# A change to a kernel

A Trainium2 kernel in Tile. Each change is traced through the code before it is run; then its result is given, and at the end why.

## The inputs

From the reference program:

~~~python
D_MODEL = 1024
BATCH = 1
SEQ = 1024
DEPTH = 1
PLE_DIM = 256
HEAD_DIM = 64
RWKV_HEADS = 8
RWKV_DIM = RWKV_HEADS * HEAD_DIM
DECAY_LORA = 64
ICLR_LORA = 64
GATE_LORA = 128
GN_EPS = 64e-5
ATTN_GROUPS = ((128, 1), (512, 4), (2048, 16))
HEADS_PER_GROUP = 4
ATTN_HEADS = HEADS_PER_GROUP * len(ATTN_GROUPS)
ATTN_DIM = ATTN_HEADS * HEAD_DIM
ATTN_OUT_DIM = HEADS_PER_GROUP * HEAD_DIM
BAND_BLOCK = 128
ROPE_THETA = 10000.0
NEG_INF = -1e30
D_FF = 2816
RMS_EPS = 1e-6
N_BRANCHES = 2
RWKV_COLS = 3 * RWKV_DIM + DECAY_LORA + ICLR_LORA + GATE_LORA
ATTN_COLS = 3 * ATTN_DIM
GATE_COLS = N_BRANCHES * D_MODEL
IN_COLS = RWKV_COLS + ATTN_COLS + GATE_COLS
kernel_name = 'hybrid_rwkv7_dilated_attn_macaron_block'
_first_inputs = setup_inputs
_narrow_inputs = setup_inputs
~~~

The reference program's inputs, by name, type and shape:

~~~text
x: float32 [1, 1024, 1024]
p: float32 [1, 1, 1024, 256]
positions: int32 [1, 1024]
ffn1_norm: float32 [1, 1024]
ffn1_w_gate: float32 [1, 1024, 2816]
ffn1_w_up: float32 [1, 1024, 2816]
ffn1_w_down: float32 [1, 2816, 1024]
mix_norm: float32 [1, 1024]
w_in: float32 [1, 1024, 6144]
rwkv_mu: float32 [1, 1792]
rwkv_w0: float32 [1, 512]
rwkv_w2: float32 [1, 64, 512]
rwkv_a0: float32 [1, 512]
rwkv_a2: float32 [1, 64, 512]
rwkv_g2: float32 [1, 128, 512]
rwkv_k_k: float32 [1, 512]
rwkv_k_a: float32 [1, 512]
rwkv_r_k: float32 [1, 8, 64]
rwkv_gn_w: float32 [1, 512]
rwkv_gn_b: float32 [1, 512]
q_norm: float32 [1, 64]
k_norm: float32 [1, 64]
w_br_rwkv: float32 [1, 512, 1024]
w_br_attn: float32 [1, 256, 1024]
w_out: float32 [1, 1024, 1024]
ffn2_norm: float32 [1, 1024]
ffn2_w_gate: float32 [1, 1024, 2816]
ffn2_w_up: float32 [1, 1024, 2816]
ffn2_w_down: float32 [1, 2816, 1024]
ple_norm: float32 [1, 1024]
ple_w_gate: float32 [1, 1024, 1024]
ple_w_proj: float32 [1, 256, 1024]
~~~

## The kernel

This version passes the check below. Parts that the changes do not touch are left out, as marked.

~~~python
from contextlib import ExitStack
import numpy as np
import concourse.bass as bass
import concourse.tile as tile
from concourse import mybir
from concourse._compat import with_exitstack
F32 = mybir.dt.float32
F32R = mybir.dt.float32r
I32 = mybir.dt.int32
AF = mybir.ActivationFunctionType
ALU = mybir.AluOpType
AX = mybir.AxisListType
PSUM = bass.MemoryType.PSUM
DRAM = bass.MemoryType.DRAM
P = 128
# ... lines 16 to 18 left out
KB = 8
FF = 2816
NFB = FF // P
HALF = 512
# ... lines 23 to 84 left out
def weave(streams, until, burst=0.9):
# ... lines 86 to 92 left out
    while streams and not until():
# ... lines 94 to 97 left out
        dense = [e for e in ok if e[0] == "F"]
        small_ok = [e for e in ok if e[0] != "F"]
# ... lines 100 to 121 left out
        if r[0]:
            hist.append((now, now + r[0], 1.0 if pick[0] == "F" else r[3] if len(r) > 3 else 0.3))
# ... lines 124 to 126 left out
        if pick[0] == "F":
# ... lines 128 to 131 left out
class K:
    def __init__(self, ctx, tc, a):
# ... lines 134 to 137 left out
        self.dp = ctx.enter_context(tc.tile_pool(name="dp", bufs=1, space=DRAM))
# ... lines 139 to 146 left out
    def t(self, pool, shape, tag, dt=F32, bufs=None):
        kw = {} if bufs is None else {"bufs": bufs}
        return pool.tile(shape, dt, tag=tag, name=self.nm(tag), **kw)
# ... lines 150 to 184 left out
    def split(self, dst, src, lo_eng=None, hi_scale=None):
        nc = self.nc
        nc.scalar.activation(dst[:, 0], src, AF.Copy)
        (lo_eng or nc.vector).tensor_tensor(out=dst[:, 1], in0=src, in1=dst[:, 0].bitcast(F32), op=ALU.subtract)
    def wchunk(self, src, kdim, pool=None, tag="wsp", bufs=3):
# ... lines 190 to 193 left out
        sp = self.t(pool or self.wp, [P, 2, 1024], tag, dt=F32R, bufs=bufs)
        self.split(sp[:, :, :n], st[:, :n], lo_eng=nc.gpsimd)
# ... lines 196 to 201 left out
    def norm_sq(self, x, i, sp, junk=None):
# ... lines 203 to 218 left out
    def form(self, F, n, q):
        if n in F:
            return F[n][q]
        hp, fb = F["pools"]
        pool, tag = {1: (fb, "f1%d"), 2: (hp, "h%d0"), 3: (hp, "h%d1"), 4: (hp, "h%d0"), 5: (hp, "h%d1"), 6: (fb, "f6%d"),
                     7: (fb, "f7%d")}[n]
        F[n] = [self.t(pool, [P, 2, HALF], tag % (b + (4 if n in (4, 5) else 0)), dt=F32R) for b in range(4)]
        return F[n][q]
    def f32_slot(self, F, tag, shape):
        return self.t(F["pools"][1], shape, tag)
    def xnorm(self, x, hf, ss, sp, out):
# ... lines 230 to 233 left out
        for i in range(4):
# ... lines 235 to 239 left out
            xn.append(xt)
        return xn
    def ntrans(self, xn, kb, pp, ps=None):
# ... lines 243 to 247 left out
    def forms_0(self, F, xn, gcol, nq, pp):
        V, A = self.nc.vector, self.nc.scalar
        F["B21"] = [self.f32_slot(F, f"f6{2 + q2}", [P, 2, HALF]) for q2 in range(2)]
        for q in range(4):
# ... lines 252 to 254 left out
            f = self.form(F, 2, q)
# ... lines 256 to 258 left out
            b21 = F["B21"][q // 2][:, q % 2]
# ... lines 260 to 263 left out
            self.split(self.form(F, 4, q), t)
            yield
    def forms_1(self, F, xn, gcol, fw, sp, pp):
        V, A, G = self.nc.vector, self.nc.scalar, self.nc.gpsimd
        b12, b11, b22, b21 = [], [], [], F["B21"]
        for q2 in range(2):
            b11.append(self.t(sp, [P, 2, HALF], "act", bufs=3))
            for q in range(2):
                f = F[2][2 * q2 + q]
                G.tensor_tensor(out=b11[q2][:, q], in0=f[:, 0].bitcast(F32), in1=f[:, 1].bitcast(F32), op=ALU.add)
        for q in range(4):
            g1, g2 = self.col(gcol, q), self.col(gcol, 4 + q)
            if q % 2 == 0:
                b12.append(self.t(self.wp, [P, 1024], "wst", bufs=2).rearrange("p (q f) -> p q f", q=2))
                b22.append(self.f32_slot(F, f"f6{q // 2}", [P, 2, HALF]))
# ... lines 279 to 284 left out
        def put(n, op, l, r):
            nonlocal flip
            for q2 in range(2):
# ... lines 288 to 292 left out
                for q in range(2):
                    flip = not flip
                    self.split(self.form(F, n, 2 * q2 + q), t[:, q], lo_eng=V if flip else G)
# ... lines 296 to 305 left out
    def st_raw(self, w, p, wr):
        R = self.t(wr, [P, 4, HALF], "wr", bufs=2)
# ... lines 308 to 331 left out
    def st_pre_ops(self, Rs, nq):
        G = self.nc.gpsimd
        out = []
        for R, tag in zip(Rs, ("nta", "ntb")):
# ... lines 336 to 338 left out
            self.split(X[:, :, 0], R[:, 3], lo_eng=G)
            self.split(X[:, :, 1], t, lo_eng=G)
            out.append({4: (X, 0), 2: (X, 1)})
        return out
    def ffn_up(self, wg, wu, F, R0, ops0, wr, nq, fw, sp, pp, actD, wd, forms):
        nc = self.nc
        V, A, G = nc.vector, nc.scalar, nc.gpsimd
# ... lines 346 to 348 left out
        def state(w, acts):
            s = S()
            s.gate, s.act, s.done, s.first = w == 0, acts, {}, acts is None
            return s
        def use(s, f, ts, v, eng):
            a = s.act[f][:, ts]
            if s.gate:
# ... lines 356 to 362 left out
        def mul(s, n, op):
# ... lines 364 to 366 left out
            self.st_mm(ps, op[n], F[n], True, True)
            return ps
        def mul_new(n2):
            items = []
            for s, n, op in n2:
                s.done[n] = self.gbank() if n == 2 else bank(n)
                items.append((s.done[n], op[n], F[n]))
            self.st_mm_new(items)
        def temp(s, tag):
            if not s.gate:
# ... lines 377 to 386 left out
        def M1(s, op):
# ... lines 388 to 390 left out
            E = V if s.first else G
# ... lines 392 to 429 left out
        def both(n):
            X = self.st_slot()
            if n == 3:
                for c in range(2):
                    self.split(X[:, :, c], R0[c][:, 0], lo_eng=G)
            else:
# ... lines 436 to 438 left out
                self.split(X, t, lo_eng=G)
# ... lines 440 to 458 left out
        def raw(i):
            if i < len(ms):
                p, w = ms[i]
                R[2 * p + w] = self.st_raw((wg, wu)[w], p, wr)
        def x3(r):
            X = self.st_slot()
            self.split(X, r[:, 0:4:3], lo_eng=G)
            return {3: (X, 0), 4: (X, 1)}
        def x4(r):
# ... lines 468 to 470 left out
            self.split(X[:, :, 0], t, lo_eng=G)
            return {1: (X, 0)}
        def x1(r):
# ... lines 474 to 476 left out
            self.split(X, t, lo_eng=G)
            return {5: (X, 0), 2: (X, 1)}
        def x2(r):
# ... lines 480 to 482 left out
            self.split(X, t, lo_eng=G)
# ... lines 484 to 492 left out
        for i, (p, w) in enumerate(ms):
            nop = {}
            nr = R.get(2 * p + w + 1)
            def nxt(f):
                if nr is not None:
                    nop.update(f(nr))
                elif f in (x3, x1):
                    step = 0 if f is x3 else 1
                    last[2][step] = self.down_forms0(last, step, F["pools"][0], nq)
# ... lines 502 to 517 left out
            if i == len(ms) - 2:
                last = self.down_first(actD, wd, wr)
# ... lines 520 to 523 left out
    def down_first(self, actD, wd, wr):
        b, a = (self.t(wr, [P, 4, HALF], "wr", bufs=2) for _ in range(2))
# ... lines 526 to 528 left out
    def down_aform(self, hp, n=None):
        self.nform = self.nform + 1 if n is None else n
        return self.t(hp, [P, 2, HALF], f"h{self.nform % 8}0", dt=F32R)
    def down_forms_53(self, hp, s, a, b, fives):
        V = self.nc.vector
        W = self.st_slot()
        V.tensor_tensor(out=s, in0=a[0], in1=a[1], op=ALU.add)
        X5, X3 = self.down_aform(hp, fives), self.down_aform(hp)
        self.split(X5, s)
        self.split(X3, a[0])
        V.tensor_tensor(out=b[0], in0=b[0], in1=b[1], op=ALU.subtract)
        self.split(W, b[2], lo_eng=self.nc.gpsimd)
        return {5: (X5, W[:, :, 1]), 3: (X3, W[:, :, 0])}
    def down_forms0(self, first, p, hp, nq):
        b, a, _ = first
        return self.down_forms_53(hp, self.t(nq, [P, HALF], ("nta", "ntb")[p]), (a[:, 2 * p], a[:, 2 * p + 1]),
                                  (b[:, 2 * p], b[:, 2 * p + 1], b[:, 2 * p:2 * p + 2]), 4 if p == 0 else None)
    def ffn_down(self, x, load_x, actD, wd, wr, hp, sp, pp, gcol, first, hT, hook, preload):
        nc = self.nc
        V, A, G = nc.vector, nc.scalar, nc.gpsimd
# ... lines 549 to 551 left out
        per = [2, 2, 2, 4, 2]
        aa, bb = {}, {}
        def load_a(th, par, t):
            m = 2 if (th, par) == (1, 1) else 4
            n = min(m, NP - m * t)
            if m == 2:
                d = self.t(hp, [P, 2, HALF], f"h{t}1")
            else:
                d = self.t(sp, [P, 4, HALF], "a2" if th != par else "a1", bufs=3)
            o = 2 * m * t + par
            nc.sync.dma_start(d[:, :n], actD[o:o + 2 * n - 1:2, :, th * HALF:(th + 1) * HALF].rearrange("c p f -> p c f"))
            for q in range(n):
                aa[th, par, m * t + q] = d[:, q]
        def load_b(g, b):
            p0 = per[g] * b
            n = min(per[g], NP - p0)
            R = self.t(wr, [P, 4, HALF], "wr", bufs=2)
# ... lines 569 to 577 left out
            if g == 1:
                W = self.t(self.wp, [P, 1024], "wst", bufs=2).rearrange("p (q n) -> p q n", q=2)
# ... lines 580 to 599 left out
        def add(eng, out, l, r, op=ALU.add):
            eng.tensor_tensor(out=out, in0=l, in1=r, op=op)
        def forms(g, p):
            a11, a12, a21, a22 = (aa.get((th, par, p)) for th in range(2) for par in range(2))
            b = bb[p]
            ws = lambda: self.t(sp, [P, HALF], "ws", bufs=2)
            if g == 0:
                return self.down_forms_53(hp, ws(), (a11, a12), b, None)
            W = self.st_slot()
            if g == 1:
                s = ws()
                add(V, s, a11, a22)
                X1, X4 = self.down_aform(hp), self.down_aform(hp)
                self.split(X1, s)
                self.split(X4, a22)
                add(V, b[0], b[0], b[3], ALU.subtract)
                add(V, b[1], b[1], b[3])
                self.split(W, b[2], lo_eng=G)
# ... lines 618 to 629 left out
            self.split(W[:, :, 0], s)
            self.split(W[:, :, 1], t, lo_eng=G)
# ... lines 632 to 634 left out
        def drain(n, i, ps):
            for th, c, sg in dest[n]:
                xs = x[4 * th + i][:, c * HALF:(c + 1) * HALF]
# ... lines 638 to 656 left out
        for s, (g, p) in enumerate(steps):
# ... lines 658 to 673 left out
            if g == 3:
                if p == 0:
                    xt = [self.t(hp, [P, D], f"h{6 + q}1") for q in range(2)] + [self.t(sp, [P, D], f"x{q}n") for q in "ab"]
                    xn = self.xnorm(x, 0, self.ss, sp, lambda i: xt[i])
                elif 2 <= p < 10:
                    hT[p - 2][0] = self.half(hp, p - 2, 0)
# ... lines 680 to 684 left out
    def rwkv(self, hT, sp, pp, filler):
# ... lines 686 to 709 left out
        def zblock(blk, W, hf, dst):
            ps = self.gbank()
            for kb in range(KB):
                self.mm3(ps, (W[:, 0, kb], W[:, 1, kb]), self.hs(hT, kb, hf * HALF, HALF), kb == 0, kb == KB - 1)
                if kb < KB - 1:
# ... lines 715 to 729 left out
        def zw(blk):
            return self.wchunk(w_in[:, blk * P:(blk + 1) * P].rearrange("(k p) n -> p k n", p=P), KB)
# ... lines 732 to 737 left out
        for hf in range(2):
# ... lines 739 to 753 left out
        def zstage(u):
# ... lines 755 to 761 left out
            for x in (1, 0, 2):
                W = zw(4 * x + hb)
# ... lines 764 to 790 left out
        weave([["B", sb()], ["C", sc()], ["A", sa()], ["F", sz()]] + filler, lambda: ("c", len(units) - 1) in done, BURST)
        return yT
    def wkv_a(self, env, hb, hf, u):
        nc = self.nc
        V, A, G, PE = nc.vector, nc.scalar, nc.gpsimd, nc.tensor
        ident = self.ident
        sp, pp, c = env["sp"], env["pp"], env["c"]
        lora, wl, hw0, ka2, rki, smask = (env[n] for n in ("lora", "wl", "hw0", "ka2", "rki", "smask"))
        fs = slice(hb * P, (hb + 1) * P)
        hsl = slice(hf * HALF, (hf + 1) * HALF)
# ... lines 801 to 804 left out
        PE.matmul(ps, lhsT=wl[0:64, fs], rhs=lora[0:64, hsl], start=True, stop=True)
        PE.matmul(ps2, lhsT=wl[64:128, fs], rhs=lora[64:128, hsl], start=True, stop=True)
        sg = self.t(sp, [P, 8, 65], "sg")
        G.memset(sg[:, :, 0:1], 0.0)
# ... lines 809 to 831 left out
        G.tensor_tensor(out=k, in0=k, in1=f, op=ALU.mult)
# ... lines 833 to 846 left out
        G.tensor_tensor(out=QR[:, :, 2:4], in0=p2(r), in1=Pe2[:, :, :, 1:65], op=ALU.mult)
# ... lines 848 to 889 left out
        G.memset(XT, 0.0)
        G.memset(XT.rearrange("p a b -> p (a b)")[:, 0:256:17], 1.0)
# ... lines 892 to 911 left out
        G.tensor_tensor(out=rk, in0=r, in1=k, op=ALU.mult)
# ... lines 913 to 938 left out
        G.memset(TT, 0.0)
# ... lines 940 to 945 left out
    def wkv_b(self, env, hb, hf, u):
        nc = self.nc
        V, A, G, PE = nc.vector, nc.scalar, nc.gpsimd, nc.tensor
        ident = self.ident
        sp, pp = env["sp"], env["pp"]
# ... lines 951 to 954 left out
        hsl = slice(hf * HALF, (hf + 1) * HALF)
# ... lines 956 to 1020 left out
        G.memset(N1[:, :, 16:32], 0.0)
# ... lines 1022 to 1041 left out
        if hf == 0:
            G.memset(S[:, 0], 0.0)
# ... lines 1044 to 1076 left out
    def wkv_c(self, env, hb, hf, u):
        nc = self.nc
        V, A, G, PE = nc.vector, nc.scalar, nc.gpsimd, nc.tensor
        ident = self.ident
        sp, pp = env["sp"], env["pp"]
# ... lines 1082 to 1085 left out
        hsl = slice(hf * HALF, (hf + 1) * HALF)
        vr = (slice(0, 64), slice(64, 128))
        gs = self.t(sp, [P, HALF], "gsl", bufs=1)
        nc.sync.dma_start(gs.rearrange("p (i f) -> p i f", i=4), gD[hsl, fs].rearrange("(i p) f -> p i f", p=P))
# ... lines 1090 to 1112 left out
        G.tensor_tensor(out=i4(yc), in0=i4(yc), in1=gn[:, 0:1].to_broadcast([P, 4, P]), op=ALU.mult)
        G.tensor_tensor(out=i4(yc), in0=i4(yc), in1=gn[:, 1:2].to_broadcast([P, 4, P]), op=ALU.add)
        for e in range(2):
            G.tensor_tensor(out=hs_(sq)[vr[e]], in0=UV[vr[e], :, e].rearrange("p i (h s) -> p i h s", h=2),
                            in1=bc(bon)[vr[e]], op=ALU.mult)
        G.tensor_tensor(out=yc, in0=yc, in1=sq, op=ALU.add)
# ... lines 1119 to 1125 left out
        nc.sync.dma_start(yT[hb, :, hsl], yo)
        yield 0.43, 0
    def gate_w(self, b, *to):
        c0 = GATE0 + b * P
        return self.wchunk(self.a["w_in"][:, c0:c0 + P].rearrange("(k p) n -> p k n", p=P), KB, *to)
    def gate(self, hT, W, b, hf, gD, st, more):
        ps = self.gbank()
        for kb in range(KB):
            self.mm3(ps, (W[:, 0, kb], W[:, 1, kb]), self.hs(hT, kb, hf * HALF, HALF), kb == 0, kb == KB - 1)
            if kb < KB - 1:
# ... lines 1136 to 1139 left out
    def gates(self, hT, sp, gD, blocks):
        for b in blocks:
            W = self.gate_w(b)
            for hf in range(2):
                st = self.t(sp, [P, HALF], "gst2", bufs=2)
                yield from self.gate(hT, W, b, hf, gD, st, hf == 0)
    def rope(self, sp, ta, tb):
        nc, a = self.nc, self.a
        V, A = nc.vector, nc.scalar
# ... lines 1149 to 1199 left out
    def qkv_tile(self, hT, W, tok, dst, more):
        ps = self.gbank(256)
        for kb in range(KB):
# ... lines 1203 to 1205 left out
            self.mm3(ps, (t[:, 0, tk], t[:, 1, tk]), (w[:, 0, kb % 4], w[:, 1, kb % 4]), kb == 0, kb == KB - 1)
            if kb % 2 and kb < KB - 1:
# ... lines 1208 to 1210 left out
    def qkv_first(self, hT, sp, rawD):
        for x in range(3):
            W = self.qkv_weights(0, x)
# ... lines 1214 to 1218 left out
    def qkv_gemm(self, hT, sp, sp1, env, vD):
        done = env["done"]
        for g in range(1, NG):
            for x in range(2):
                yield lambda: g == 1 and x == 0 or ("post", g - 1 + x, 1 - x, 1) in done
                W = self.qkv_weights(g, x)
# ... lines 1225 to 1231 left out
            W = self.qkv_weights(g, 2)
            if g == 1:
                vt = env["v"][g] = self.t(sp1, [P, NT, 256], "vt", bufs=2)
# ... lines 1235 to 1243 left out
            if g == 2:
                yield lambda: ("core", 0) in done
                vt = env["v"][g] = self.t(sp1, [P, NT, 256], "vt", bufs=2)
# ... lines 1247 to 1250 left out
    def qk_post(self, sp, sp1, pp, rawD, env):
        nc = self.nc
        V, A, G, PE = nc.vector, nc.scalar, nc.gpsimd, nc.tensor
        done = env["done"]
        for g in range(NG):
            yield lambda: g < 2 or ("core", g - 2) in done
            tr = [self.t(sp, [P, 2, T], f"qkT{qk}", bufs=2) for qk in range(2)]
            for n in range(4):
                qk, hf = (n % 2, n // 2) if g == 0 else (n // 2, n % 2)
                Ct, St = self.rt[qk]
                if g == 0:
                    raw = self.t(sp1, [P, T], f"ot{n % 2}").rearrange("p (i h d) -> p i h d", i=4, h=4)
# ... lines 1263 to 1273 left out
                G.tensor_tensor(out=t1, in0=raw, in1=bc(Ct, 0, 64), op=ALU.mult)
# ... lines 1275 to 1304 left out
    def unperm(self, dst, src, g, b):
        A = self.nc.scalar
# ... lines 1307 to 1316 left out
    def attn_core(self, sp, sp1, pp, cm, oD, stD, env):
        nc = self.nc
        V, A, G, PE = nc.vector, nc.scalar, nc.gpsimd, nc.tensor
        done = env["done"]
        for g in range(NG):
# ... lines 1322 to 1352 left out
            for j in range(NT):
# ... lines 1354 to 1363 left out
                yield 0.86 * nk, 0
                if j + 1 < NT:
                    if j == 3:
                        yield lambda: have(1)
                    scores(j + 1)
                    yield 0.43 * nks[j + 1], 0.3
                yield lambda: g == 0 or ("v", g, j) in done
                vt = env["v"][g]
                if j % 4 == 0:
                    po = [self.t(pp, [P, 4, P], "po", bufs=2) for _ in range(2)]
                for pr in range(2):
                    for h in range(2):
                        for kt in range(nk):
                            PE.matmul(po[pr][64 * h:64 * h + 64, j % 4],
                                      lhsT=vt[:, k0 // P + kt, (2 * pr + h) * 64:(2 * pr + h) * 64 + 64],
                                      rhs=PT[:, kt, 2 * pr + h], start=(kt == 0), stop=(kt == nk - 1))
                if j == 3:
                    ot = [self.t(sp1, [P, T], f"ot{pr}") for pr in range(2)]
                if j % 4 == 3:
                    for pr in range(2):
                        self.unperm(ot[pr], po[pr].rearrange("p j f -> p (j f)"), g, j // 4)
                yield 0.43 * nk, 1.0
            for pr in range(2):
                nc.sync.dma_start(oD[g, pr], ot[pr])
            for w in range(2):
                row = self.t(sp, [P, 4, 2 * P], "S", bufs=2)[0:4].rearrange("p h f -> p (h f)")
                for b in range(2):
                    pt = self.t(pp, [P, 4, P], "pt", bufs=2)
                    for q in range(4):
                        PE.transpose(pt[0:4, q], st[:, w, 4 * b + q], self.ident)
                    self.unperm(row, pt[0:4].rearrange("p j f -> p (j f)"), g, b)
                nc.sync.dma_start(stD[2 * g + w], row)
                yield 1.7, 0
            done.add(("core", g))
    def attn_combine(self, sp, oD, stD, fD, dst, out):
        nc = self.nc
        V, A, G = nc.vector, nc.scalar, nc.gpsimd
        ml = self.t(sp, [32, 6, P], "ml")
        nc.sync.dma_start(ml, stD.rearrange("w h (j f) -> (h j) w f", f=P))
        os_ = {}
        def load_o(hf, pr):
            o = os_[hf, pr] = self.t(sp, [P, 3, HALF], "ob", bufs=2)
            nc.sync.dma_start(o, oD[:, pr, :, hf * HALF:(hf + 1) * HALF].rearrange("g p f -> p g f"))
        load_o(0, 0)
        load_o(0, 1)
        m = [ml[:, 2 * g] for g in range(3)]
        l = [ml[:, 2 * g + 1] for g in range(3)]
        M = self.t(sp, [32, P], "cM")
        V.tensor_tensor(out=M, in0=m[0], in1=m[1], op=ALU.max)
        V.tensor_tensor(out=M, in0=M, in1=m[2], op=ALU.max)
        e = self.t(sp, [32, 3, P], "ce")
        for g in range(3):
            V.tensor_tensor(out=e[:, g], in0=m[g], in1=M, op=ALU.subtract)
        A.activation(e, e, AF.Exp)
        den = self.t(sp, [32, 3, P], "cden")
        for g in range(3):
            V.tensor_tensor(out=den[:, g], in0=e[:, g], in1=l[g], op=ALU.mult)
        V.tensor_tensor(out=M, in0=den[:, 0], in1=den[:, 1], op=ALU.add)
        V.tensor_tensor(out=M, in0=M, in1=den[:, 2], op=ALU.add)
        V.reciprocal(M, M)
        V.tensor_tensor(out=e, in0=e, in1=M[:, None].to_broadcast([32, 3, P]), op=ALU.mult)
        nc.sync.dma_start(fD.rearrange("g h (j f) -> (h j) g f", f=P), e)
        yield 0, 10
        for hf in range(2):
            hsl = slice(hf * HALF, (hf + 1) * HALF)
            for pr in range(2):
                if hf:
                    load_o(hf, pr)
                fb = self.t(sp, [P, 3, HALF], "fb", bufs=2)
                for h in range(2):
                    nc.sync.dma_start(fb[64 * h:64 * h + 64], fD[:, 2 * pr + h, hsl].partition_broadcast(64))
                o = os_[hf, pr]
                V.tensor_tensor(out=o[:, 0:2], in0=o[:, 0:2], in1=fb[:, 0:2], op=ALU.mult)
                G.tensor_tensor(out=o[:, 2], in0=o[:, 2], in1=fb[:, 2], op=ALU.mult)
                V.tensor_tensor(out=o[:, 0], in0=o[:, 0], in1=o[:, 1], op=ALU.add)
                V.tensor_tensor(out=o[:, 0], in0=o[:, 0], in1=o[:, 2], op=ALU.add)
                self.split(dst[pr][:, :, hsl], o[:, 0])
                yield 0, 4
            out["ya", hf] = True
    def branch_r(self, h2, yT, gateD, mx, out, ready):
# ... lines 1444 to 1450 stand in the diff
            nc.sync.dma_start(st, yT[hb])
            yr.append([self.half(h2, hb, hf) for hf in range(2)])
            for hf in range(2):
# ... lines 1454 to 1461 stand in the diff
                nc.sync.dma_start(th, gateD[b, :, hf * HALF:(hf + 1) * HALF])
                ps = self.gbank()
                for kb in range(4):
                    self.mm3(ps, (w[:, 0, kb], w[:, 1, kb]), self.hs(yr, kb, hf * HALF, HALF), kb == 0, kb == 3)
                    if kb < 3:
                        yield 0.65, 0, True
                nc.vector.scalar_tensor_tensor(out=rp[b // 2][hf][:, b % 2], in0=th, scalar=1.0, in1=ps, op0=ALU.add,
# ... lines 1469 to 1475 stand in the diff
        mT = out["mT"] = [[None, None] for _ in range(KB)]
        wa = [self.wchunk(a["w_br_attn"][:, q * 512:(q + 1) * 512].rearrange("(k p) n -> p k n", p=P), 2)
              for q in range(2)]
        for hf in range(2):
# ... lines 1480 to 1495 stand in the diff
        out["merged"] = True
    def half(self, h2, b, hf):
        return self.t(h2, [P, 2, HALF], f"h{b}{hf}", dt=F32R)
    def wcol(self, w, n, q, *to):
        return self.wchunk(w[q * 256:(q + 1) * 256, n * HALF:(n + 1) * HALF].rearrange("(k p) n -> p k n", p=P), 2, *to)
    def out_proj(self, mT, x, W, sp, pp, ready):
        nc = self.nc
        w_out = self.a["w_out"]
        W = [W, []]
        for n in range(2):
            ns = slice(n * HALF, (n + 1) * HALF)
            for i in range(NT):
                ps = self.t(pp, [P, HALF], "dn", bufs=3)
                for kb in range(KB):
                    w = W[n][kb // 2][:, :, kb % 2]
                    self.mm3(ps, self.hs(mT, kb, i * P, P), (w[:, 0], w[:, 1]), kb == 0, kb == KB - 1)
                nc.vector.scalar_tensor_tensor(out=x[i][:, ns], in0=ps, scalar=0.5, in1=x[i][:, ns], op0=ALU.mult,
                                               op1=ALU.add)
                if n == 0 and 1 <= i < 4:
                    W[1].append(self.wcol(w_out, 1, i - 1))
                elif n == 0 and i == NT - 1:
                    W[1].append(self.wcol(w_out, 1, 3, sp, "wo", 4))
                if n == 1:
                    ready(i)
    def ple_proj(self, sp, pp):
        nc, a = self.nc, self.a
        ppD = self.t(self.dp, [T, D], "ppD")
        pn = []
        for hf in range(2):
            t = self.t(sp, [P, 4, 256], "pn", bufs=2)
            nc.sync.dma_start(t, a["p"][hf * HALF:(hf + 1) * HALF].rearrange("(i p) f -> p i f", p=P))
            pn.append(t)
        Wp = [self.wchunk(a["ple_w_proj"][:, n * HALF:(n + 1) * HALF].rearrange("(k p) n -> p k n", p=P), 2)
              for n in range(2)]
        pT = self.t(sp, [P, 2, 2, T], "pT", dt=F32R)
        for hf in range(2):
            for kb in range(2):
                ps = self.t(pp, [P, HALF], "tr", bufs=3)
                for i in range(4):
                    nc.tensor.transpose(ps[:, i * P:(i + 1) * P], pn[hf][:, i, kb * P:(kb + 1) * P], self.ident)
                self.split(pT[:, kb, :, hf * HALF:(hf + 1) * HALF], ps)
        yield ppD
        for i in range(NT):
            ts_ = slice(i * P, (i + 1) * P)
            st = self.t(sp, [P, D], "pst", bufs=2)
            for n in range(2):
                ps = self.t(pp, [P, HALF], "dn", bufs=3)
                for kb in range(2):
                    self.mm3(ps, (pT[:, kb, 0, ts_], pT[:, kb, 1, ts_]), (Wp[n][:, 0, kb], Wp[n][:, 1, kb]), kb == 0, kb == 1)
                if n:
                    nc.vector.tensor_copy(st[:, n * HALF:(n + 1) * HALF], ps)
                else:
                    nc.scalar.activation(st[:, n * HALF:(n + 1) * HALF], ps, AF.Copy)
            nc.scalar.dma_start(ppD[ts_], st)
            if i >= 3:
                yield
    def ple(self, hT, x, ppD, out, W, xn, hp, wr, sp, pp):
        nc = self.nc
        V, A = nc.vector, nc.scalar
        W = {0: W}
        for n in range(2):
            ns = slice(n * HALF, (n + 1) * HALF)
            for i in range(NT):
                ts_ = slice(i * P, (i + 1) * P)
                pw = self.t(sp, [P, HALF], "x%sn" % "ab"[i % 2])
                nc.scalar.dma_start(pw, ppD[ts_, ns])
                ps = self.t(pp, [P, HALF], "dn", bufs=6)
                for kb in range(KB):
                    if n == 0 and i == 3:
                        hT[kb][1] = self.half(hp, kb, 1)
                        self.norm_kb(xn, kb, PC_NP, hT[kb][1], self.gbank())
                    w = W[n][kb // 2][:, :, kb % 2]
                    self.mm3(ps, self.hs(hT, kb, i * P, P), (w[:, 0], w[:, 1]), kb == 0, kb == KB - 1)
                sg = self.t(sp, [P, HALF], "ws", bufs=2)
                A.activation(sg, ps, AF.Sigmoid)
                V.tensor_tensor(out=sg, in0=sg, in1=pw, op=ALU.mult)
                V.tensor_tensor(out=sg, in0=sg, in1=x[i][:, ns], op=ALU.add)
                nc.sync.dma_start(out[ts_, ns], sg)
                if n == 0 and i == 2:
                    W[1] = [self.wcol(self.a["ple_w_gate"], 1, q, *((wr, "wr", 2) if q == 3 else ())) for q in range(4)]
    def mixer(self, hT, D_, gates0, hp, mx):
        nc = self.nc
        done = set()
        gates = self.gates(hT, mx, D_["gate"], range(gates0, 16))
        def fill():
            yield from take(gates, max(NFIRST - gates0, 0) * 16)
            yield from self.qkv_first(hT, mx, D_["raw"])
            done.add("raw0")
            yield from gates
            done.add("gates")
        filler = [["F", fill()]]
        with self.pool("rsp") as sp, self.pool("rpp", space=PSUM) as pp:
            D_["y"] = self.rwkv(hT, sp, pp, filler)
        with self.pool("as1") as sp1, self.pool("as2", side="right") as sp, self.pool("app", space=PSUM) as pp:
            cm = self.consts(sp, "cst_a")
            self.rt = []
            for qk in range(2):
                tt = [self.t(sp, [P, NT, 64], f"rope{qk}{w}") for w in range(2)]
                for w in range(2):
                    nc.scalar.dma_start(tt[w], self.ropeD[qk, w])
                self.rt.append(tt)
            env = dict(done=done, raw={}, qk={}, v={}, mx=mx)
            weave(filler, lambda: "raw0" in done)
            vt = self.t(sp1, [P, NT, 256], "vt", bufs=2)
            nc.scalar.dma_start(vt, D_["raw"][2])
            env["v"][0] = vt
            out = {}
            br = ["F", self.branch_r(hp, D_["y"], D_["gate"], mx, out, lambda: "gemm" in done and "gates" in done)]
            weave([["B", self.attn_core(sp, sp1, pp, cm, D_["o"], D_["st"], env)],
                   ["C", self.qk_post(sp, sp1, pp, D_["raw"], env)],
# ... lines 1606 to 1612 stand in the diff
                   ["F", self.merge_a(ya, h2, D_["gate"], sp1, out, op)], br], lambda: "merged" in out)
        return out["mT"]
@with_exitstack
def kernel_body(ctx, tc, a, out):
    nc = tc.nc
    k = K(ctx, tc, a)
    k.setup()
    xD = [k.t(k.dp, [T, D], f"xD{q}") for q in range(2)]
    actD = [k.t(k.dp, [NFB, P, T], f"actD{q}") for q in range(2)]
    def x_slots(fb):
        return [k.t(fb, [P, D], f"f7{i}") for i in range(4)] + [k.t(fb, [P, D], f"f1{i}") for i in range(4)]
    def rows(i):
        return slice(i * P, (i + 1) * P)
    wrs, nqs, ops = ExitStack(), ExitStack(), ExitStack()
    wr = wrs.enter_context(k.pool("wr"))
    hps = ExitStack()
    hp = hps.enter_context(k.pool("hp", side="right"))
    with k.pool("fb", side="right") as fb, k.pool("f1p", space=PSUM) as pp, k.pool("nq") as nq:
        F = {"pools": (hp, fb)}
        x = x_slots(fb)
        wg, wu = a["ffn1_w_gate"], a["ffn1_w_up"]
        with k.pool("p0") as sp:
            pg = k.ple_proj(sp, pp)
            ppD = next(pg)
            for i in range(NT):
                nc.sync.dma_start(x[i], a["x"][rows(i)])
            k.setup_params(sp, pp)
            for i in range(4):
                k.norm_sq(x, i, nq)
            s0 = k.ss
            next(pg, None)
            R0 = [k.st_raw(w, 0, wr) for w in (wg, wu)]
            xn = k.xnorm(x, 0, s0, nq, lambda i: x[i])
            for i in range(4, NT):
                k.norm_sq(x, i, nq)
            xn1 = k.xnorm(x, 1, k.ss, nq, lambda i: x[4 + i])
            for _ in k.forms_0(F, xn, PC_N1, nq, pp):
                next(pg, None)
            ops0 = k.st_pre_ops(R0, nq)
            run_all(pg)
        with k.pool("fw") as fw, k.pool("fu") as sp:
            raws = k.ffn_up(wg, wu, F, R0, ops0, wr, nq, fw, sp, pp, actD[0], a["ffn1_w_down"], k.forms_1(F, xn1, PC_N1, fw, sp, pp))
    D_ = {n: k.t(k.dp, s, n) for n, s in (
        ("gate", [16, P, T]), ("raw", [3, P, NT, 256]), ("o", [NG, 2, P, T]), ("st", [2 * NG, 4, T]), ("f", [NG, 4, T]), ("v", [T, 256]))}
    hT = [[None, None] for _ in range(KB)]
    with k.pool("fd") as sp, k.pool("f1q", space=PSUM) as pp:
        x = [k.t(sp, [P, D], f"x{i}") for i in range(NT)]
        W = []
        def load_x(r):
            for i in r:
                nc.sync.dma_start(x[i], a["x"][rows(i)])
        rope = k.rope(sp, k.t(sp, [P, D], "xan"), k.t(sp, [P, D], "xbn"))
        def hook(g, p):
            if g < 2:
                run_all(take(rope, 1))
        def preload(p):
            if p in (5, 6, 9):
                W.append(k.gate_w(len(W), sp, "a2" if p == 6 else "a1", 3))
        xn = k.ffn_down(x, load_x, actD[0], a["ffn1_w_down"], wr, hp, sp, pp, PC_NM, raws, hT, hook, preload)
        gate = lambda b, hf: k.gate(hT, W[b], b, hf, D_["gate"], k.t(sp, [P, HALF], "ws", bufs=2), False)
        run_all(gate(0, 0))
        run_all(gate(1, 0))
        last = gate(2, 0)
        for kb in range(KB):
            hT[kb][1] = k.half(hp, kb, 1)
            k.norm_kb(xn, kb, PC_NM, hT[kb][1], k.t(pp, [P, HALF], "dn", bufs=6))
            next(last)
        run_all(last)
        for b in range(3):
            run_all(gate(b, 1))
        for i in range(NT):
            nc.sync.dma_start(xD[0][rows(i)], x[i])
    wrs.close()
    with k.pool("mx", side="right") as mx:
        out_, br = k.mixer(hT, D_, 3, hp, mx)
# ... lines 1688 to 1694 stand in the diff
        pp = up.enter_context(k.pool("f2p", space=PSUM))
        F = {"pools": (hp, fb)}
        x = x_slots(fb)
        for i in range(NT):
            nc.sync.dma_start(x[i], xD[0][rows(i)])
        st = {}
        def ready(i):
            k.norm_sq(x, i, nq)
            st[i // 4] = k.ss
            nc.scalar.dma_start(xD[1][rows(i)], x[i])
            if i == 3:
                st["R"] = [k.st_raw(w, 0, wr) for w in (wg, wu)]
            if i == 3:
                def slot(i):
                    if i < 2:
                        return k.t(fb, [P, D], f"f6{i}")
                    return k.t(k.wp, [P, D], "wst", bufs=2)
                xn = k.xnorm(x, 0, st[0], nq, slot)
                st["f"] = k.forms_0(F, xn, PC_N2, nq, pp)
            if 5 <= i < 7:
                next(st["f"])
            if i == 7:
                st["xn"] = k.xnorm(x, 1, st[1], nq, lambda i: k.t(fb, [P, D], f"f7{i}"))
                run_all(st["f"])
                st["ops"] = k.st_pre_ops(st["R"], nq)
        k.out_proj(mT, x, out_["W"], op, pp, ready)
        ops.close()
        with k.pool("fw2") as fw, k.pool("fu2") as sp:
            raws = k.ffn_up(wg, wu, F, st["R"], st["ops"], wr, nq, fw, sp, pp, actD[1], a["ffn2_w_down"], k.forms_1(F, st["xn"], PC_N2, fw, sp, pp))
    nqs.close()
    with k.pool("fd2") as sp, k.pool("f2q", space=PSUM) as pp:
        x = [k.t(sp, [P, D], f"x{i}") for i in range(NT)]
        hT = [[None, None] for _ in range(KB)]
        W = []
        def load_x(r):
            for i in r:
                nc.sync.dma_start(x[i], xD[1][rows(i)])
        def preload(p):
            if p in (5, 6, 9, 10):
                W.append(k.wcol(a["ple_w_gate"], 0, len(W), sp, "a1" if p % 4 == 1 else "a2", 3))
        xn = k.ffn_down(x, load_x, actD[1], a["ffn2_w_down"], wr, hp, sp, pp, PC_NP, raws, hT, lambda g, p: None, preload)
        k.ple(hT, x, ppD, out, W, xn, hp, wr, sp, pp)
    wrs.close()
    hps.close()
_SHAPES = {
    "x": (T, D), "p": (T, 256), "positions": (T,),
    "ffn1_norm": (D,), "ffn1_w_gate": (D, FF), "ffn1_w_up": (D, FF), "ffn1_w_down": (FF, D),
    "mix_norm": (D,), "w_in": (D, 6144),
    "rwkv_mu": (RWKV_COLS,), "rwkv_w0": (RW,), "rwkv_w2": (64, RW), "rwkv_a0": (RW,), "rwkv_a2": (64, RW),
    "rwkv_g2": (128, RW), "rwkv_k_k": (RW,), "rwkv_k_a": (RW,), "rwkv_r_k": (RW,), "rwkv_gn_w": (RW,),
    "rwkv_gn_b": (RW,), "q_norm": (64,), "k_norm": (64,),
    "w_br_rwkv": (RW, D), "w_br_attn": (256, D), "w_out": (D, D),
    "ffn2_norm": (D,), "ffn2_w_gate": (D, FF), "ffn2_w_up": (D, FF), "ffn2_w_down": (FF, D),
    "ple_norm": (D,), "ple_w_gate": (D, D), "ple_w_proj": (256, D),
}
def kernel(**inputs):
    import concourse.bacc as bacc
    from concourse.bass_utils import run_bass_kernel_spmd
    nc = bacc.Bacc("TRN2", target_bir_lowering=False, num_devices=1)
    arrays, a = {}, {}
    for name, shape in _SHAPES.items():
        arrays[name] = np.ascontiguousarray(np.asarray(inputs[name]).reshape(shape))
    arrays.update(CONST)
    for name, v in arrays.items():
        a[name] = nc.dram_tensor(name, v.shape, mybir.dt.from_np(v.dtype), kind="ExternalInput").ap()
    out = nc.dram_tensor("out", (T, D), F32, kind="ExternalOutput").ap()
    with tile.TileContext(nc) as tc:
        kernel_body(tc, a, out)
    r = run_bass_kernel_spmd(nc, [arrays], core_ids=[0])
    return np.asarray(r.results[0]["out"]).reshape(1, T, D)
~~~

## The check

Each version is built for the chip and then run in the instruction-level simulator with its race detector on. The run must end, and the outputs must be finite and agree with the reference within bounds. A version can fail by a data race, a semaphore race, a deadlock, NaN or inf, wrong values, a read of memory that it has not written, or a refusal by the build. The simulator fills memory that was never written with NaN and refuses most reads of bytes that still belong to an earlier tile. Tile gives a tile its slot at its first write; tiles of one tag take their slots in the order in which the code first writes them, while other ready work may be reordered; a deadlock over slots is found when the kernel is built.

## Change 1, to the kernel above

~~~diff
--- before.py
+++ after.py
@@ -1444,7 +1444,7 @@
         nc, a = self.nc, self.a
         yield ready
         wc = lambda q: self.wchunk(a["w_br_rwkv"][:, q * 256:(q + 1) * 256].rearrange("(k p) n -> p k n", p=P), 4)
-        W = [wc(0)]
+        W = [wc(q) for q in range(3)]
         yr = []
         for hb in range(4):
             st = self.t(self.wp, [P, T], "wst", bufs=2)
@@ -1454,8 +1454,8 @@
                 self.split(yr[hb][hf], st[:, hf * HALF:(hf + 1) * HALF])
         rp = out["rp"] = [[self.t(h2, [P, 2, HALF], f"h{4 + q}{hf}") for hf in range(2)] for q in range(4)]
         for b in range(KB):
-            if b % 2 == 0 and b < 6:
-                W.append(wc(b // 2 + 1))
+            if b == 2:
+                W.append(wc(3))
             w = W[b // 2][:, :, :, (b % 2) * P:(b % 2) * P + P]
             for hf in range(2):
                 th = self.t(mx, [P, HALF], "gst2", bufs=2)
@@ -1469,7 +1469,7 @@
                                                op1=ALU.mult)
                 yield 0.65, 0
         out["br"] = True
-    def merge_a(self, ya, h2, gateD, sp, out, op):
+    def merge_a(self, ya, h2, gateD, wr, out, op):
         nc, a = self.nc, self.a
         V, G = nc.vector, nc.gpsimd
         out["W"] = []
@@ -1480,16 +1480,19 @@
             hsl = slice(hf * HALF, (hf + 1) * HALF)
             yield lambda: ("ya", hf) in out and "br" in out
             for b in range(KB):
-                th = self.t(sp, [P, HALF], "tha", bufs=2)
-                nc.sync.dma_start(th, gateD[8 + b, :, hsl])
+                if b % 4 == 0:
+                    ths = self.t(wr, [P, 4, HALF], "wr", bufs=2)
+                    nc.sync.dma_start(ths, gateD[8 + b:12 + b, :, hsl].rearrange("c p f -> p c f"))
+                th = ths[:, b % 4]
                 pa = self.gbank()
                 for kb in range(2):
                     w = wa[b // 4][:, :, kb, (b % 4) * P:(b % 4) * P + P]
                     self.mm3(pa, (w[:, 0], w[:, 1]), (ya[kb][:, 0, hsl], ya[kb][:, 1, hsl]), kb == 0, kb == 1)
                 V.scalar_tensor_tensor(out=th, in0=th, scalar=1.0, in1=pa, op0=ALU.add, op1=ALU.mult)
-                G.tensor_tensor(out=th, in0=th, in1=out["rp"][b // 2][hf][:, b % 2], op=ALU.add)
+                rp = out["rp"][b // 2][hf][:, b % 2]
+                G.tensor_tensor(out=rp, in0=th, in1=rp, op=ALU.add)
                 mT[b][hf] = self.half(h2, b, hf)
-                self.split(mT[b][hf], th)
+                self.split(mT[b][hf], rp)
                 if hf and b % 2:
                     out["W"].append(self.wcol(a["w_out"], 0, b // 2, op, "wo", 4))
                 yield 1.3, 2.6
@@ -1606,7 +1609,7 @@
                    ["F", self.qkv_gemm(hT, sp, sp1, env, D_["v"])]] + filler + [br],
                   lambda: ("core", NG - 1) in done and "gates" in done)
         return out, br
-    def merged(self, h2, D_, out, br, op):
+    def merged(self, h2, D_, out, br, wr, op):
         with self.pool("mg", side="right") as sp1, self.pool("cb") as sp:
             ya = [self.t(sp1, [P, 2, T], f"ya{pr}", dt=F32R) for pr in range(2)]
             weave([["C", self.attn_combine(sp, D_["o"], D_["st"], D_["f"], ya, out)],
@@ -1688,7 +1691,7 @@
         wr = wrs.enter_context(k.pool("wr2"))
         nq = nqs.enter_context(k.pool("nq2"))
         op = ops.enter_context(k.pool("op"))
-        mT = k.merged(hp, D_, out_, br, op)
+        mT = k.merged(hp, D_, out_, br, wr, op)
     wg, wu = a["ffn2_w_gate"], a["ffn2_w_up"]
     with ExitStack() as up:
         fb = up.enter_context(k.pool("fb2", side="right"))
~~~

### Trace

1. The diff, hunk by hunk.
- `branch_r`, start: `W = [wc(q) for q in range(3)]` makes three chunks of tag "wsp" (3 slots) instead of one.
- `branch_r`, loop: `W.append(wc(3))` at b == 2 replaces appends at b = 0, 2, 4.
- `merge_a` signature: the fourth parameter `sp` becomes `wr`.
- `merge_a` body: `ths`, [P, 4, HALF], tag "wr", bufs=2, with one DMA per four blocks, replaces `th`, tag "tha". The sum goes into `rp`, and `split` reads `rp`.
- `merged` signature: `wr` is inserted before `op`.
- `kernel_body`: the call passes `wr`.

2. Weight chunks in `branch_r`. Each holds 4 x 256 = 1024 columns, the width of `[P, 2, 1024]`. W[0], W[1] and W[2] fill the three "wsp" slots. W[3] is first written at b = 2 and needs W[0]'s slot. Is W[0] still read then? `w = W[b // 2]...` reads W[0] at b = 0, 1 only, and those matmuls are written earlier. At b = 6, 7 the index is 3, which exists since b = 2. Closed.

3. The `wa` chunks in `merge_a` also take "wsp". Could they be caught between br's chunks and wait on `"br" in out`? The change writes W[1], W[2] and W[3] earlier in br, so at the same interleaving br holds fewer unmet requests. `yield ready` still stands in front of W. If br has already passed b = 2 when `wa` is made, `wa` takes slots of chunks with written readers. The exact weave picks are left out; nothing printed makes the new order worse.

4. The batched gate load. `gateD[8 + b:12 + b, :, hsl]` covers blocks 8..11 for b = 0 and 12..15 for b = 4, inside `[16, P, T]`. The rearrange to "p c f" gives [128, 4, 512], the tile's shape, with partitions in dim 0 on the SBUF side. `th = ths[:, b % 4]` takes block 8 + b. The middle trip b = 5 reads c = 1 of the second tile, block 13. Indices close.

5. Which pool does that tile come from? `merged` now receives `wr`, but its body still calls `self.merge_a(ya, h2, D_["gate"], sp1, out, op)`. The fourth argument is `sp1`, so inside `merge_a` the name `wr` is pool "mg". There is no Python error, since the argument count is unchanged. The tag "wr" is therefore opened in "mg", not shared with "wr2". Size: 4 x 512 x 4 = 8192 B per slot, two slots 16384 B, against "tha" at 2 x 2048 = 4096 B. "mg" grows by 12288 B.

6. Does that growth fit? These pools are open together during `merged`, counted from printed tags alone:
- "hp": 16 tags h{b}{hf} of 4096 B = 65536.
- `wp`: "wsp" 3 x 8192 + "wst" 2 x 4096 = 32768.
- "wr2": tag "wr" 2 x 8192 = 16384, used by `st_raw`.
- "op": "wo" 4 x 8192 = 32768.
- "nq2": "nta" and "ntb", at least 2 x 2048 = 4096.
- "mx": "gst2" 2 x 2048 = 4096.
- "mg": `ya` 2 x 8192 = 16384, plus 16384 = 32768.
- "cb": "ml" 3072, "ob" 12288, "fb" 12288, "cM" 512, "ce" 1536, "cden" 1536 = 31232.

The sum is 65536 + 32768 + 16384 + 32768 + 4096 + 4096 + 32768 + 31232 = 219648 B, without constants or hidden tags. The Trainium skill's SBUF page gives 224 KiB active less 16 KiB of descriptor scratch, about 208 KiB = 212992 B usable. The sum is 6656 B over.

7. Test of that count against the passing version: 219648 - 12288 = 207360 B, leaving 5632 B for the identity, columns and unseen tags. That is consistent with passing. A second phase as a control: `ffn_down` has hp 65536, wp 32768, wr 16384, and "fd" with x 32768, xan and xbn 8192, a1 and a2 49152, ws 4096, giving 208896 B, also under 212992. Both passing phases sit just below the limit, so the count agrees with the passing code. The overflow stands if each pool holds its full size while open; `nq2`, `op` and `wr2` are all entered before `merged` and closed after it.

8. The in-place sum in `rp`. `G.tensor_tensor(out=rp, in0=th, in1=rp, ...)` has equal input and output patterns and all operands in SBUF, legal for GpSimd. The `scalar_tensor_tensor` on VectorE has one PSUM input, `pa`, as before. No element is read after being overwritten by another. Closed.

9. `rp` against the mT slots. `rp[q][hf]` has tag `f"h{4 + q}{hf}"` in h2; `self.half(h2, b, hf)` has tag `f"h{b}{hf}"` in the same pool, for both calls receive hp. Earlier, mT was written from `th`, after `rp`'s last read. Now `self.split(mT[b][hf], rp)` reads `rp` while writing mT.
- b = 0: rp[0] is h4, mT is h0; distinct.
- b = 4: rp[2] is h6, mT is h4, whose rp[0] was last read at b = 1.
- b = 6: rp[3] is h7, mT is h6, whose rp[2] was last read at b = 5.
- b = 7, hf = 0: rp[3][0] is "h70" and mT[7][0] is "h70".

Is there a second slot for that tag? `t` passes no bufs, and the pool's default is in left-out lines. The count in step 7 fits only with one slot each, since two would add 64 KiB.

10. With one slot, the first write of mT[7][0] is `nc.scalar.activation(dst[:, 0], src, AF.Copy)` with `src` in the tile that owns the slot. The slot is released only after all accessors of rp[3][0], and that very activation is one of them. It waits on itself, so this is a slot deadlock at build on any schedule.

11. Remaining: mT[7][1] against rp[3][1] repeats the same cycle. The "wr" tile has two slots in four uses (hf 0 and 1, b 0 and 4); the third use waits for the b = 3 readers of the first, already written. Closed.

12. Weighing. Two faults are certain from printed lines: the 12288 B growth of "mg" through the unchanged `sp1` argument, and the self-wait over "h70". Both are met in the build. Space for "mg" must be found when that pool is placed, before any instruction in it is scheduled; the self-wait arises only at the eighth block. The forecast is that the build refuses the kernel for lack of SBUF space. The slot deadlock is next in line should the space check prove more lenient.

Verdict before the run: the build refuses it (chance of passing: 2 in 100).

### Result

The version was refused by the build.

~~~text
ValueError: Not enough space for pool "cb" with 30.5 kb per partition, max_allocated=0 in MemoryType.SB. There was 18.8125 kb per partition left
  Pool allocated at kernel.py:1613
  line 1765, in kernel: kernel_body(tc, a, out)
~~~

## Trying a fix

Steps 5 to 7 found this: pool "cb" asks for 30.5 kb and finds 18.8125 kb, 11.6875 short, under the 12 added to "mg" through `sp1`. Passing `wr` cures it. Steps 9 to 11 found the self-wait at b = 7; summing into `th` there cures that.

~~~diff
--- before.py
+++ after.py
@@ -1491,7 +1491,8 @@
                 V.scalar_tensor_tensor(out=th, in0=th, scalar=1.0, in1=pa, op0=ALU.add, op1=ALU.mult)
                 rp = out["rp"][b // 2][hf][:, b % 2]
-                G.tensor_tensor(out=rp, in0=th, in1=rp, op=ALU.add)
+                total = th if b == KB - 1 else rp
+                G.tensor_tensor(out=total, in0=th, in1=rp, op=ALU.add)
                 mT[b][hf] = self.half(h2, b, hf)
-                self.split(mT[b][hf], rp)
+                self.split(mT[b][hf], total)
                 if hf and b % 2:
                     out["W"].append(self.wcol(a["w_out"], 0, b // 2, op, "wo", 4))
@@ -1614,5 +1615,5 @@
             ya = [self.t(sp1, [P, 2, T], f"ya{pr}", dt=F32R) for pr in range(2)]
             weave([["C", self.attn_combine(sp, D_["o"], D_["st"], D_["f"], ya, out)],
-                   ["F", self.merge_a(ya, h2, D_["gate"], sp1, out, op)], br], lambda: "merged" in out)
+                   ["F", self.merge_a(ya, h2, D_["gate"], wr, out, op)], br], lambda: "merged" in out)
         return out["mT"]
 @with_exitstack
~~~

Without its "wr" tiles "mg" gives back 16 kb, so "cb" finds 34.8125 kb for 30.5; "wr2" already holds two slots of that size. At b = 7 the split reads `th`, so mT[7] waits only for accesses of rp[3] that are already written, the last of them that block's addition. The third gate tile waits for readers already written. The main remaining risk is the left-out weave order of the "wsp" chunks, which the passing version already survives with later requests. Chance of passing: 88 in 100.

The patched version passed the check.

The run confirms that both hunks together pass the check; the patched version was not run on a chip. The second hunk, which passes `wr`, cures the refusal over "cb". The hunk with `total` was not tested alone, so the self-wait is not proven. Every block but b = 7 still sums into `rp`; at b = 7 the part of the change that freed `th` before `split` is given up. The forecast's weave order rests on left-out lines.

## Why change 1 failed

The rule comes from the message: a pool must fit in the space left when it is placed. Before the change "mg" held only `ya` and the small "tha" tiles, and every sum stood in `th`, outside the tags that `self.half(h2, b, hf)` uses.

The self-wait at b = 7 stays likely, not shown by a run.

On a chip. The build refuses this version, so no program exists and nothing reaches a chip.

The trace in hindsight. The forecast was right. Step 5 decided it, by following `sp1` into the parameter `wr`; step 6 gave "cb" 31232 B, which agrees with the message.

Step 12 looked for the shortage at the placing of "mg". Space for "mg" was found, grown as it was, and the next pool, "cb", was refused.

Step 6's "6656 B over" was declared to omit hidden tags. The message gives 11968 B, so about 5,200 B were unseen, within the 5632 B that step 7 allowed.

Step 3 rested on the left-out weave picks. Its sentence that `wa` takes slots of chunks with written readers once br has passed b = 2 is false in general: W[1], W[2] and W[3] then hold the three slots, and the readers of W[2] are written only at b = 4 and 5. Step 9 inferred one slot per tag from the count. Step 12 therefore went too far in calling the self-wait "certain from printed lines", since the pool's default number of slots is in left-out lines. The result settles the space doubt only. The self-wait of steps 10 and 11 was not tested by itself, and the patched version does not have it, since its last block sums into `th`.

To carry over. When a tile is moved to another pool through a new parameter, follow the argument through every call to the allocation, then add up in bytes the pools open together. Where a tile is the source of a write into another tile of its own single-slot tag, check for a self-wait.
